# A change to a kernel

A Trainium2 kernel in Tile. Each change is traced through the code before it is run; then its result is given, and at the end why.

## The inputs

From the reference program:

~~~python
D_MODEL = 1024
BATCH = 1
SEQ = 256
DEPTH = 2
N_A_LAYERS = DEPTH // 2
N_B_LAYERS = DEPTH - N_A_LAYERS
N_DENSE = (DEPTH + 1) // 2
N_MOE = DEPTH // 2
CONV_K = 31
N_HEADS = 16
HEAD_DIM = D_MODEL // N_HEADS
MOBA_BLOCK = 256
MOBA_TOPK = 3
Q_CHUNK = 32
D_FF = ((8 * D_MODEL // 3 + 255) // 256) * 256
N_EXPERTS = 8
TOP_K_EXPERTS = 2
D_FF_EXPERT = 7 * D_MODEL // 2
ALPHA = (2.0 * DEPTH) ** 0.25
BETA = (8.0 * DEPTH) ** -0.25
LN_EPS = 1e-5
NEG_INF = -1e30
ADA_INIT = 0.5
kernel_name = "yoco_conformer_moba_deepnorm_moe"
_drawn_inputs = setup_inputs
def setup_inputs(seed: int = 0) -> dict:
    key = jax.random.key(seed)
    ks = jax.random.split(key, 32)
    D = D_MODEL
    def nrm(k, shape, std):
        return jax.random.normal(k, shape, dtype=jnp.float32) * std
    return {
        "x": nrm(ks[0], (BATCH, SEQ, D), 1.0),
        "c": nrm(ks[1], (BATCH, D), 1.0),
        "ada_w": nrm(ks[2], (DEPTH, D, 6 * D), ADA_INIT * D ** -0.5),
        "ada_b": nrm(ks[3], (DEPTH, 6 * D), 0.01),
        "ln_g": 1.0 + nrm(ks[4], (DEPTH, 2, D), 0.05),
        "ln_b": nrm(ks[5], (DEPTH, 2, D), 0.01),
        "conv_in_w": nrm(ks[6], (N_A_LAYERS, D, 2 * D), D ** -0.5),
        "conv_in_b": nrm(ks[7], (N_A_LAYERS, 2 * D), 0.01),
        "conv_dw_w": nrm(ks[8], (N_A_LAYERS, CONV_K, D), CONV_K ** -0.5),
        "conv_dw_b": nrm(ks[9], (N_A_LAYERS, D), 0.01),
        "conv_norm_g": 1.0 + nrm(ks[10], (N_A_LAYERS, D), 0.05),
        "conv_norm_b": nrm(ks[11], (N_A_LAYERS, D), 0.01),
        "conv_out_w": nrm(ks[12], (N_A_LAYERS, D, D), BETA * D ** -0.5),
        "conv_out_b": nrm(ks[13], (N_A_LAYERS, D), 0.01),
        "kv_ada_w": nrm(ks[14], (D, 2 * D), ADA_INIT * D ** -0.5),
        "kv_ada_b": nrm(ks[15], (2 * D,), 0.01),
        "w_kv": nrm(ks[16], (D, 2 * D), D ** -0.5),
        "w_q": nrm(ks[17], (N_B_LAYERS, D, D), D ** -0.5),
        "w_o": nrm(ks[18], (N_B_LAYERS, D, D), BETA * D ** -0.5),
        "ffn_w13": nrm(ks[19], (N_DENSE, D, 2 * D_FF), D ** -0.5),
        "ffn_w2": nrm(ks[20], (N_DENSE, D_FF, D), BETA * D_FF ** -0.5),
        "router_w": nrm(ks[21], (N_MOE, D, N_EXPERTS), D ** -0.5),
        "router_b": nrm(ks[22], (N_MOE, N_EXPERTS), 0.01),
        "moe_w13": nrm(ks[23], (N_MOE, N_EXPERTS, D, 2 * D_FF_EXPERT), D ** -0.5),
        "moe_w2": nrm(ks[24], (N_MOE, N_EXPERTS, D_FF_EXPERT, D), BETA * D_FF_EXPERT ** -0.5),
    }
def setup_inputs(seed=0):
    import zlib
    import numpy as np
    out = dict(_drawn_inputs(seed))
    spreads = {}
    factors = {'ada_b': 3.382,
     'conv_in_b': 5.185,
     'conv_dw_b': 4.795,
     'conv_norm_g': 2.732,
     'conv_norm_b': 20.804,
     'conv_out_b': 3.24,
     'kv_ada_b': 5.922,
     'router_b': 3.058}
    for name, (base, spread) in spreads.items():
        noise = np.random.default_rng([zlib.crc32(name.encode()), seed]).standard_normal(out[name].shape)
        drawn = base * np.exp(spread * noise) if base else spread * noise
        out[name] = jnp.asarray(drawn.astype(out[name].dtype))
    for name, factor in factors.items():
        out[name] = (out[name] * factor).astype(out[name].dtype)
    return out
~~~

## The kernel

This version passes the check below. Parts that the changes do not touch are left out, as marked.

~~~python
import math
from contextlib import ExitStack
import numpy as np
import concourse.bass as bass
import concourse.tile as tile
from concourse import mybir
from concourse.masks import make_identity
from concourse._compat import with_exitstack
F32 = mybir.dt.float32
F32R = mybir.dt.float32r
I32 = mybir.dt.int32
U32 = mybir.dt.uint32
AF = mybir.ActivationFunctionType
ALU = mybir.AluOpType
AX = mybir.AxisListType
P = 128
D = 1024
KB = D // P
S = 256
NT = S // P
CK = 31
H = 16
DH = 64
FF = 2816
NE = 8
FE = 3584
CAP = 128
ALPHA = (2.0 * 2) ** 0.25
EPS = 1e-5
SLOPES = [2.0 ** (-8.0 * (h + 1) / H) for h in range(H)]
MASKED = 2.56e32
_INS = ["x", "c", "ada_w", "ada_b", "ln_g", "ln_b", "conv_in_w", "conv_in_b", "conv_dw_w", "conv_dw_b",
        "conv_norm_g", "conv_norm_b", "conv_out_w", "conv_out_b", "kv_ada_w", "kv_ada_b", "w_kv", "w_q",
        "w_o", "ffn_w13", "ffn_w2", "router_w", "router_b", "moe_w13", "moe_w2"]
CONV_VECTOR = (((0, 0, CK), (2, 0, CK)), ((4, 0, CK), (5, 18, CK)))
CONV_POOL = ((1, 0, CK), (3, 0, CK), (5, 0, 18))
CONV_TENSOR = (6, 7)
@with_exitstack
def build(ctx: ExitStack, tc: tile.TileContext, a: dict, dbg: dict | None = None):
    nc = tc.nc
    cpool = ctx.enter_context(tc.tile_pool(name="cpool", bufs=1))
    wraw = ctx.enter_context(tc.tile_pool(name="wraw", bufs=6))
    wsp = ctx.enter_context(tc.tile_pool(name="wsp", bufs=3))
    act = ctx.enter_context(tc.tile_pool(name="act", bufs=1))
    tmp = ctx.enter_context(tc.tile_pool(name="tmp", bufs=2))
    small = ctx.enter_context(tc.tile_pool(name="small", bufs=2))
    psum = ctx.enter_context(tc.tile_pool(name="psum", bufs=4, space=bass.MemoryType.PSUM))
    def dump(name, ap):
        if dbg is not None and name in dbg:
            nc.sync.dma_start(dbg[name], ap)
    def after(*ins):
        stack = ExitStack()
        for i in ins:
            stack.enter_context(tc.issue_after(i.ins))
        return stack
    def mmps(name):
        return psum.tile([P, 512], F32, tag="mm", name=name, bufs=3)
    def accps(name):
        return psum.tile([P, 512], F32, tag="acc", name=name)
    def sideps(name):
        return psum.tile([P, 512], F32, tag="side", name=name, bufs=1)
    crows = small.tile([KB, P], F32, tag="crows", name="crows", bufs=1)
    nc.sync.dma_start(crows[:], a["c"][0].rearrange("(k p) -> k p", p=P))
    dwrows = tmp.tile([124, 2, P], F32, tag="g32", name="dwrows")
    nc.scalar.dma_start(dwrows[:], a["conv_dw_w"][0].rearrange("j (k p) -> (j k) p", p=P)
                        .rearrange("(u r) p -> r u p", u=2))
    ident = cpool.tile([P, P], F32, name="ident")
    make_identity(nc, ident)
    ones = cpool.tile([P, P], F32, name="ones")
    nc.gpsimd.memset(ones[:], 1.0)
    ps = mmps("ps_c")
    nc.tensor.transpose(ps[:, :KB], crows[:], ident[:KB, :KB])
    cact = cpool.tile([P, KB], F32, name="cact")
    nc.scalar.activation(cact[:], ps[:, :KB], AF.Sigmoid)
    nc.vector.tensor_tensor(cact[:], cact[:], ps[:, :KB], op=ALU.mult)
    crep = cpool.tile([P, KB, 32], F32, name="crep")
    nc.vector.tensor_copy(crep[:], cact[:, :, None].to_broadcast([P, KB, 32]))
    rows = tmp.tile([104, P], F32, tag="h32", name="rows")
# ... lines 79 to 85 left out
    dwT = cpool.tile([P, CK * KB], F32, name="dwT")
    ps = mmps("ps_dw")
# ... lines 88 to 90 left out
    C_IN_B, C_DW_B, C_NG, C_NB, C_LNG, C_LNB = 0, 16, 24, 32, 40, 72
    xtm = act.tile([P, NT, D], F32, tag="xtm", name="xtm")
    def columns():
        cols = cpool.tile([P, 104], F32, name="cols")
        ps = mmps("ps_cols")
        nc.tensor.transpose(ps[:, :104], rows[:], ident[:104, :104])
        nc.vector.tensor_copy(cols[:], ps[:, :104])
        return cols
    spare = {"e2_0_256": ("cd", 4), "eu0_1024_0": ("cd", 4), "eu0_1024_1": ("xtm", 1)}
    def load(src, shape, name, parts=1):
        if name in spare:
            tag, bufs = spare.pop(name)
            t = act.tile([P] + list(shape), F32, tag=tag, name=name, bufs=bufs)
        else:
            t = wraw.tile([P] + list(shape), F32, tag="raw", name=name)
        n = shape[0] // parts
        for i in range(parts):
            last_load[:] = [nc.sync.dma_start(t[:, i * n:(i + 1) * n], src[:, i * n:(i + 1) * n])]
        return t
    last_load = []
    last_split, last_mm, last_norm, last_gt = [], [], [], []
    def split(raw, shape, name, spare=False, parts=1):
        if spare:
            hi, lo = [act.tile([P] + list(shape), F32R, tag="cd", name=f"{name}_{u}", bufs=4) for u in "hl"]
        else:
            hi = wsp.tile([P] + list(shape), F32R, tag="whi", name=name + "_h")
            lo = wsp.tile([P] + list(shape), F32R, tag="wlo", name=name + "_l")
        n = shape[0] // parts
        for i in range(parts):
            ks = slice(i * n, (i + 1) * n)
            ia = nc.scalar.activation(hi[:, ks], raw[:, ks], AF.Copy)
            iv = nc.vector.tensor_tensor(lo[:, ks], raw[:, ks], hi[:, ks].bitcast(F32), op=ALU.subtract)
        last_split[:] = [ia, iv]
        return hi, lo
    def wtile(src, shape, name, spare=False, parts=1):
        return split(load(src, shape, name, parts), shape, name, spare, parts)
    def mm3(out, l, r, start, stop):
        (lh, ll), (rh, rl) = l, r
        nc.tensor.matmul(out, lh, rh, start=start, stop=False)
        nc.tensor.matmul(out, ll, rh, start=False, stop=False)
        return nc.tensor.matmul(out, lh, rl, start=False, stop=stop)
    class Ada:
        def __init__(self, w, b, name):
            self.w, self.b, self.name, self.k, self.raw = w, b, name, [0, 0], {}
            self.ps = sideps(name + "_ps")
        def fetch(self, h, n=KB // 2):
            for q in range(self.k[h], min(KB // 2, self.k[h] + n)):
                if (h, q) not in self.raw:
                    self.raw[h, q] = load(self.w[q * 2 * P:(q + 1) * 2 * P, h * D:(h + 1) * D]
                                          .rearrange("(j p) n -> p j n", p=P), [2, D], f"{self.name}_w{h}{q}",
                                              2 if (self.name, h, q) == ("e00", 0, 3) else 1)
        def step(self, h, n=KB // 2):
            self.fetch(h, n)
            for q in range(self.k[h], min(KB // 2, self.k[h] + n)):
                raw = self.raw.pop((h, q))
                for j in range(2):
                    for g in range(4):
                        nc.tensor.matmul(self.ps[32 * g:32 * g + 32, h * 256:(h + 1) * 256], crep[:, 2 * q + j, :],
                                         raw[:, j, g * 256:(g + 1) * 256], start=(q == 0 and j == 0),
                                         stop=(q == KB // 2 - 1 and j == 1))
            self.k[h] = min(KB // 2, self.k[h] + n)
        def done(self, h):
            self.step(h)
            bias = tmp.tile([P, 256], F32, tag="adab", name=f"{self.name}_b{h}", bufs=2)
            nc.sync.dma_start(bias[:], self.b[h * D:(h + 1) * D].rearrange("(g n) -> g n", g=4)[:, None, :]
                              .to_broadcast([4, 32, 256]))
            e = small.tile([P, 256], F32, tag="adae", name=f"{self.name}_e{h}", bufs=2)
            nc.vector.tensor_tensor(e[:], self.ps[:, h * 256:(h + 1) * 256], bias[:], op=ALU.add)
            return e
    def ada_cols(e, name):
        c = small.tile([P, KB], F32, tag="adac", name=name + "_c", bufs=9)
        ps = mmps(name + "_tr")
        for m in range(2):
            nc.tensor.transpose(ps[:, m * P:(m + 1) * P], e[:, m * P:(m + 1) * P], ident[:])
        nc.vector.tensor_copy(c[:].rearrange("p (g m) -> p g m", g=4),
                              ps[:, :2 * P].rearrange("p (m g r) -> p g m r", m=2, g=4)[:, :, :, 0])
        return c
    def row_parts(e, name):
        for g in range(4):
            ps = mmps(f"{name}_ps{g}")
            gs = slice(32 * g, 32 * g + 1)
            nc.tensor.matmul(ps[:, :256], ones[gs, :], e[gs, :], start=True, stop=True)
            yield slice(g * 256, (g + 1) * 256), ps[:, :256]
    def gate_row(e, name):
        r = act.tile([P, D], F32, tag="grow", name=name, bufs=1)
        for sl, ps in row_parts(e, name):
            nc.scalar.activation(r[:, sl], ps, AF.Copy, bias=1.0)
        return r
    def row_bcast(src, name, tag="row", bufs=2):
        r = act.tile([P, D], F32, tag=tag, name=name, bufs=bufs)
        nc.sync.dma_start(r[:], src[None, :].to_broadcast([P, D]))
        return r
    def affine(sc, sh, ln, name):
        A = small.tile([P, KB], F32, tag="affA", name=name + "_A", bufs=4)
        B = small.tile([P, KB], F32, tag="affB", name=name + "_B", bufs=4)
# ... lines 186 to 195 left out
    def pair8(name, tag, shape=(KB, S)):
        n = {"ab": 2, "cd": 4}[tag]
        return [act.tile([P] + list(shape), F32R, tag=tag, name=f"{name}_{u}", bufs=n) for u in "hl"]
    def to_dmajor(src, name):
        pss = [accps(f"{name}_tr{q}") for q in range(KB // 2)]
        for t in range(NT):
            for q in range(KB // 2):
                for j in range(2):
                    k = 2 * q + j
                    tr = nc.tensor.transpose(pss[q][:, j * S + t * P:j * S + (t + 1) * P],
                                             src[:, t, k * P:(k + 1) * P], ident[:])
        last_mm[:] = [tr]
        return pss
    def modulate(pss, aff, name, tag):
        (A, B), (hh, hl) = aff, pair8(name, tag)
        for q, ps in enumerate(pss):
            h32 = tmp.tile([P, 2, S], F32, tag="h32", name=f"{name}_f{q}")
            ks = slice(2 * q, 2 * q + 2)
            for j in range(2):
                k = 2 * q + j
                la = nc.scalar.activation(h32[:, j, :], ps[:, j * S:(j + 1) * S], AF.Identity,
                                          scale=A[:, k:k + 1], bias=B[:, k:k + 1])
            nc.vector.tensor_copy(hh[:, ks, :], h32[:])
            lv = nc.vector.tensor_tensor(hl[:, ks, :], h32[:], hh[:, ks, :].bitcast(F32), op=ALU.subtract)
        return (hh, hl), (la, lv)
    def rstd_of(var, name, n=1, out=None):
        w = small.tile([P, 3, n], F32, tag=f"lnw{n}", name=name + "_w")
# ... lines 223 to 236 left out
    def post_ln(acc, G, XB, name):
        xhat = XB if acc is None else act.tile([P, NT, D], F32, tag="big0", name=name)
        for t in range(NT):
            st = small.tile([P, 2, 6], F32, tag="bnst", name=f"{name}_st{t}")
# ... lines 241 to 246 left out
            mv = small.tile([P, 2], F32, tag="bnmv", name=f"{name}_mv{t}")
# ... lines 248 to 252 left out
    def ln_rows(ln):
        l, i = divmod(ln, 2)
        return row_bcast(a["ln_g"][l, i], f"lng{ln}"), row_bcast(a["ln_b"][l, i], f"lnb{ln}")
    def next_xb(xhat, rows, name):
        xb = act.tile([P, NT, D], F32, tag="xtm", name=name)
        g, b = rows
        for t in range(NT):
            for n in range(2):
                ns = slice(n * 512, (n + 1) * 512)
                nc.vector.scalar_tensor_tensor(xb[:, t, ns], xhat[:, t, ns], ALPHA, g[:, ns], op0=ALU.mult,
                                               op1=ALU.mult)
        for t in range(NT):
            for n in range(2):
                ns = slice(n * 512, (n + 1) * 512)
                nc.vector.scalar_tensor_tensor(xb[:, t, ns], b[:, ns], ALPHA, xb[:, t, ns], op0=ALU.mult, op1=ALU.add)
        return xb
    def rows_tm(acc, tiles, nrows):
        for t in range(NT):
            ts = slice(t * P, (t + 1) * P)
            for n in range(2):
                cs = slice(n * 512, (n + 1) * 512)
                for r0, (gh, gl, b0), (wh, wl) in tiles:
                    for j in range(2):
                        last_mm[:] = [mm3(acc[t][n][:], (gh[:, b0 + j, ts], gl[:, b0 + j, ts]), (wh[:, j, cs], wl[:, j, cs]),
                            r0 + j * P == 0, r0 + j * P == nrows - P)]
    def row_tile(w, r0, name, spare=False):
        return wtile(w[r0:r0 + 2 * P, :].rearrange("(k p) n -> p k n", p=P), [2, D], f"{name}{r0}", spare)
    def proj_tm(hT, w, name, behind=()):
        acc = [[accps(f"{name}_a{t}{n}") for n in range(2)] for t in range(NT)]
        tiles = [(q * 2 * P, (hT[0], hT[1], 2 * q), w[q] if isinstance(w, list) else row_tile(w, q * 2 * P, name))
                 for q in range(KB // 2)]
        for i, part in enumerate((tiles[:1], tiles[1:2], tiles[2:])):
            with after(*behind[i:i + 1]):
                rows_tm(acc, part, D)
        return acc
    def coltile(w, c0, width, q, name, parts=1):
        n = 2048 // width
        return wtile(w[q * n * P:(q + 1) * n * P, c0:c0 + width].rearrange("(k p) n -> p k n", p=P), [n, width],
                     f"{name}_{q}", parts=parts)
    def colchunk(w, c0, width, name, lead=(), parts=1):
        return list(lead) + [coltile(w, c0, width, q, name, parts) for q in range(len(lead), KB * width // 2048)]
    def dmajor(ps, tiles, hT):
        k0 = 0
        for wh, wl in tiles:
            n = wh.shape[1]
            for f in range(2 * len(ps)):
                out = ps[f // 2][:, f % 2 * S:(f % 2 + 1) * S]
                fs = slice(f * P, (f + 1) * P)
                for k in range(n):
                    mm3(out, (wh[:, k, fs], wl[:, k, fs]), (hT[0][:, k0 + k, :], hT[1][:, k0 + k, :]),
                        k0 + k == 0 and f % 2 == 0, k0 + k == KB - 1 and f % 2 == 1)
            k0 += n
    aw, ab = a["ada_w"], a["ada_b"]
    def ada_group(l, g, name):
        return Ada(aw[l, :, g * 2048:(g + 1) * 2048], ab[l, g * 2048:(g + 1) * 2048], name)
    dgs = {}
    def tap_w(i, j):
        return dwT[:, j * KB + i:j * KB + i + 1]
    def conv_diag(i, u):
        dgs[i, u] = act.tile([P, 16, P], F32, tag="cd", name=f"dg{i}_{u}", bufs=4)
        for j in range(16 * u, min(CK, 16 * u + 16)):
            nc.scalar.activation(dgs[i, u][:, j % 16, :], ident[:], AF.Copy, scale=tap_w(i, j))
    for i, u in ((CONV_TENSOR[0], 0), (CONV_TENSOR[0], 1), (CONV_TENSOR[1], 0)):
# ... lines 316 to 324 left out
    A, B = affine(c00c[:], c00h[:], None, "aff0")
    hT, behind = modulate(xps, (A, B), "h0", "ab")
    U = act.tile([P, KB, S + CK - 1], F32, tag="big0", name="U")
    nc.gpsimd.memset(U[:, :, 0:CK - 1], 0.0)
    dw = act.tile([P, KB, S], F32, tag="cd", name="dw", bufs=4)
    win = a["conv_in_w"][0]
    def conv_vector(grp):
        dst, ps = {}, [accps(f"cvv{i}") for i, _, _ in grp]
        for u, (i, j0, j1) in enumerate(grp):
            dst[i] = dw[:, i, :] if j0 == 0 else tmp.tile([P, S], F32, tag="g32", name=f"cp{i}")[:]
# ... lines 335 to 345 left out
    def conv_pool(i, j0, j1):
        nc.scalar.activation(dw[:, i, :], U[:, i, j0:j0 + S], AF.Identity, scale=tap_w(i, j0),
                             bias=cols[:, C_DW_B + i:C_DW_B + i + 1])
        for b0 in range(j0 + 1, j1, 4):
            pr = tmp.tile([P, 4, S], F32, tag="gm", name=f"pr{i}_{b0}")
            for j in range(b0, min(j1, b0 + 4)):
                nc.scalar.activation(pr[:, j - b0, :], U[:, i, j:j + S], AF.Copy, scale=tap_w(i, j))
                nc.gpsimd.tensor_tensor(dw[:, i, :], dw[:, i, :], pr[:, j - b0, :], op=ALU.add)
    def conv_tensor(i):
        ps = mmps(f"cv{i}")
        for j in range(CK):
            nc.tensor.matmul(ps[:, :S], dgs[i, j // 16][:, j % 16, :], U[:, i, j:j + S], start=(j == 0),
                             stop=(j == CK - 1))
        nc.scalar.activation(dw[:, i, :], ps[:, :S], AF.Identity, bias=cols[:, C_DW_B + i:C_DW_B + i + 1])
    for ch in range(4):
        with after(*(() if ch == 0 else behind)):
            wg = colchunk(win, D + ch * 256, 256, f"cig{ch}", parts=1 if ch else 2)
        ps = mmps(f"cgp{ch}")
        sg = tmp.tile([P, 2, S], F32, tag="h32", name=f"sg{ch}")
# ... lines 365 to 371 left out
        ps = mmps(f"cap{ch}")
# ... lines 373 to 380 left out
    parts = {}
# ... lines 382 to 399 left out
    bst = small.tile([P, NT, KB // 2, 6], F32, tag="cnst", name="cn_st", bufs=1)
    for i, k0 in enumerate((0, 2, 4, 6)):
        ps = mmps(f"cn_tr{k0}")
# ... lines 403 to 407 left out
    mv = small.tile([P, NT, 2], F32, tag="cnmv", name="cn_mv", bufs=1)
    for t in range(NT):
        nc.vector.bn_aggr(mv[:, t, :], bst[:, t])
    rn = small.tile([P, 2, NT], F32, tag="cnrn", name="cn_rn", bufs=1)
    rc = rstd_of(mv[:, :, 1], "cn", n=NT)
    dgm = tmp.tile([P, 2 * NT, P], F32, tag="g32", name="cn_dg")
# ... lines 414 to 429 left out
    for q in range(KB // 2):
        ks = slice(2 * q, 2 * q + 2)
# ... lines 432 to 434 left out
        z32 = tmp.tile([P, 2, S], F32, tag="h32", name=f"z{q}")
# ... lines 436 to 447 left out
    lead = [coltile(w13, 0, 512, 0, "fa0")]
# ... lines 449 to 453 left out
    ekv = Ada(a["kv_ada_w"], a["kv_ada_b"], "ekv")
# ... lines 455 to 462 left out
    def ffn_up(c0, width, lead=()):
        nb = width // P
        gt = act.tile([P, 2, nb, S], F32R, tag="cd", name=f"gt{c0}", bufs=4)
# ... lines 466 to 470 left out
        for q, ps in enumerate(pss):
            ss.append(tmp.tile([P, 512], F32, tag="h32", name=f"s{c0}_{q}"))
# ... lines 473 to 476 left out
        for q, ps in enumerate(pss):
            g = tmp.tile([P, 512], F32, tag="g32", name=f"g{c0}_{q}")
            nc.vector.tensor_tensor(g[:], ss[q][:], ps[:], op=ALU.mult)
            ghq = gh[:, 2 * q:2 * q + 2, :].rearrange("p k s -> p (k s)")
            nc.scalar.activation(ghq, g[:], AF.Copy)
            nc.vector.tensor_tensor(gl[:, 2 * q:2 * q + 2, :].rearrange("p k s -> p (k s)"), g[:],
                                    ghq.bitcast(F32), op=ALU.subtract)
        return [(c0 + 2 * q * P, (gh, gl, 2 * q)) for q in range(nb // 2)]
    def ffn_down(parts):
        rows_tm(acc, [(r0, b0, row_tile(w2, r0, "f2_")) for r0, b0 in parts], FF)
    pend = []
    for i, c0 in enumerate(range(0, FF, 512)):
        if i == 0:
            with after(last[1]):
                nxt = ffn_up(c0, 512, lead)
            with after(last_split[1]):
                xb = next_xb(xh0, lnr, "xb1")
            lnr = ln_rows(1)
        else:
            nxt = ffn_up(c0, min(512, FF - c0))
        if i == 0:
            G02 = gate_row(G02e, "G02")
        if i < 2:
            ekv.step(i)
        if i == 2:
            ckvh, ckvc = [ada_cols(ekv.done(h), f"ckv{h}") for h in range(2)]
            e10 = ada_group(1, 0, "e10")
        if i in (3, 4):
            e10.step(i - 3)
        if i == 4:
            c10h, c10c = [ada_cols(e10.done(h), f"c10{h}") for h in range(2)]
            e11 = ada_group(1, 1, "e11")
        while len(pend) > 1:
            ffn_down([pend.pop(0)])
        pend += nxt
    while len(pend) > 2:
        ffn_down([pend.pop(0)])
    ffn_down(pend)
    wkv, wq, wo = a["w_kv"], a["w_q"][0], a["w_o"][0]
    lead = [coltile(wq, 0, 512, 0, "qk0q")]
    e11.fetch(0)
    e11.fetch(1)
    with after(*last_mm):
        e11.step(0)
    xh1 = post_ln(acc, G02, xb, "xh1")
    dump("xh1", xh1[:])
    aq, akv = affine(c10c[:], c10h[:], 1, "affq"), affine(ckvc[:], ckvh[:], 1, "affkv")
    pss = to_dmajor(xh1, "x2")
    with after(*last_mm):
        e11.step(1)
    hq, last = modulate(pss, aq, "hq", "cd")
    with after(*last):
        lead.append(coltile(wq, 0, 512, 1, "qk0q"))
    hkv, last = modulate(pss, akv, "hkv", "ab")
    qT = act.tile([P, KB, S], F32, tag="big0", name="qT")
    kT = act.tile([P, KB, S], F32, tag="cd", name="kT", bufs=4)
    V = act.tile([P, NT, D], F32, tag="cd", name="V", bufs=4)
# ... lines 534 to 549 left out
    SP = [(0, P), (P, P + S)]
    dist = act.tile([P, P + S], F32, tag="dist", name="dist")
# ... lines 552 to 557 left out
    def scores(hb, bank):
        sc = act.tile([P, 2, P + S], F32, tag="cd", name=f"sc{hb}", bufs=4)
        mx = small.tile([P, NT, 2], F32, tag="mx", name=f"mx{hb}")
        sm = small.tile([P, NT, 2], F32, tag="sm", name=f"sm{hb}")
        for u in range(2):
            us = slice(u * DH, (u + 1) * DH)
            pss = bank(f"pss{hb}_{u}")
            for t, (c0, c1) in enumerate(SP):
                nc.tensor.matmul(pss[:, c0:c1], qT[us, hb, t * P:(t + 1) * P], kT[us, hb, :c1 - c0],
                                 start=True, stop=True)
            nc.vector.scalar_tensor_tensor(sc[:, u, :], dist[:], -SLOPES[2 * hb + u], pss[:, :P + S],
                                           op0=ALU.mult, op1=ALU.add)
        for t, (c0, c1) in enumerate(SP):
            nc.vector.tensor_reduce(mx[:, t, :], sc[:, :, c0:c1], axis=AX.X, op=ALU.max, negate=True)
            for u in range(2):
                nc.scalar.activation(sc[:, u, c0:c1], sc[:, u, c0:c1], AF.Exp, bias=mx[:, t, u:u + 1],
                                     accum_out=sm[:, t, u:u + 1])
        nc.vector.reciprocal(sm[:], sm[:])
        for t, (c0, c1) in enumerate(SP):
            for u in range(2):
                nc.vector.tensor_scalar(sc[:, u, c0:c1], sc[:, u, c0:c1], sm[:, t, u:u + 1], None, op0=ALU.mult)
        return sc
    scs = {hb: scores(hb, mmps) for hb in range(2)}
    acc = proj_tm(hkv, wkv[:, D:2 * D], "vproj")
    e12 = ada_group(1, 2, "e12")
    c12c = ada_cols(e12.done(0), "c12c")
    for t in range(NT):
        for n in range(2):
            nc.scalar.activation(V[:, t, n * 512:(n + 1) * 512], acc[t][n][:], AF.Copy)
    oh, ol = pair8("o", "ab")
    pvs = []
    for hb in range(KB):
        sc = scs.pop(hb)
        pso = mmps(f"pso{hb}")
        PT = tmp.tile([P, 2, S + P], F32, tag="gm", name=f"PT{hb}")
        psT = [mmps(f"psT{hb}_{u}") for u in range(2)]
        for u in range(2):
            for t, (c0, c1) in enumerate(SP):
                for kt in range(t + 1):
                    d0 = t * P if kt == 0 else S
                    nc.tensor.transpose(psT[u][:, d0:d0 + P], sc[:, u, c0 + kt * P:c0 + (kt + 1) * P], ident[:])
            nc.scalar.activation(PT[:, u, :], psT[u][:, :S + P], AF.Copy)
        for u in range(2):
            us = slice(u * DH, (u + 1) * DH)
            vs = slice((2 * hb + u) * DH, (2 * hb + u + 1) * DH)
            nc.tensor.matmul(pso[us, 0:S], V[:, 0, vs], PT[:, u, 0:S], start=True, stop=False)
            pvs.append(nc.tensor.matmul(pso[us, P:S], V[:, 1, vs], PT[:, u, S:S + P], start=False, stop=True))
        nc.scalar.activation(oh[:, hb, :], pso[:, :S], AF.Copy)
        nc.vector.tensor_tensor(ol[:, hb, :], pso[:, :S], oh[:, hb, :].bitcast(F32), op=ALU.subtract)
        if hb + 2 < KB:
            scs[hb + 2] = scores(hb + 2, accps)
    acc = proj_tm((oh, ol), wo, "wo", [pvs[0], pvs[0], pvs[-1]])
    lead = [coltile(a["moe_w13"][0, 0], 0, 512, 0, "eu0_0")]
    sel = cpool.tile([P, NE], F32, name="sel")
# ... lines 612 to 614 left out
    rw = act.tile([P, KB, 32], F32, tag="dist", name="rw")
    nc.gpsimd.memset(rw[:], 0.0)
    nc.sync.dma_start(rw[:, :, :NE], a["router_w"][0].rearrange("(k p) e -> p k e", p=P))
    rb = act.tile([P, NE], F32, tag="rb", name="rb")
    nc.sync.dma_start(rb[:], a["router_b"][0][None, :].to_broadcast([P, NE]))
    ioe = small.tile([P, CAP], F32, tag="ioe", name="ioe", bufs=1)
    nc.gpsimd.iota(ioe[:], pattern=[[1, CAP]], base=0, channel_multiplier=0, allow_small_or_imprecise_dtypes=True)
    tri = cpool.tile([P, P], F32, name="tri")
    nc.gpsimd.affine_select(out=tri[:], in_=ones[:], pattern=[[1, P]], compare_op=ALU.is_gt, fill=0.0, base=0,
                            channel_multiplier=-1)
    xh2 = post_ln(acc, G11, xb, "xh2")
    dump("xh2", xh2[:])
    with after(*last_mm):
        e12.step(1)
    pss = to_dmajor(xh2, "x3")
    A, B = affine(c12c[:], c11h[:], 2, "aff3")
    psl = mmps("logits")
    for q, ps in enumerate(pss):
        h32 = tmp.tile([P, 2, S], F32, tag="h32", name=f"r_f{q}")
        for j in range(2):
            k = 2 * q + j
            if j == 0:
                la = nc.scalar.activation(h32[:, j, :], ps[:, j * S:(j + 1) * S], AF.Identity, scale=A[:, k:k + 1],
                                          bias=B[:, k:k + 1])
            else:
                lv = nc.vector.tensor_scalar(h32[:, j, :], ps[:, j * S:(j + 1) * S], A[:, k:k + 1], B[:, k:k + 1],
                                             op0=ALU.mult, op1=ALU.add)
            g = k % 4
            nc.tensor.matmul(psl[32 * g:32 * g + 32, :S], rw[:, k, :], h32[:, j, :], start=(k < 4), stop=(k >= 4))
    lgT = tmp.tile([P, S], F32, tag="g32", name="lgT")
    nc.scalar.activation(lgT[:], psl[:, :S], AF.Copy)
    psl = mmps("logits_t")
    for t in range(NT):
        nc.tensor.matmul(psl[:, t * NE:(t + 1) * NE], lgT[:, t * P:(t + 1) * P], sel[:], start=True, stop=True)
    xgh, xgl = pair8("xg", "ab", (NT, D))
    for t in range(NT):
        with after(*([la] if t else [])):
            nc.scalar.activation(xgh[:, t, :], xh2[:, t, :], AF.Copy)
            nc.gpsimd.tensor_tensor(xgl[:, t, :], xh2[:, t, :], xgh[:, t, :].bitcast(F32), op=ALU.subtract)
    lg = small.tile([P, NT, NE], F32, tag="lg", name="lg", bufs=1)
    nc.vector.tensor_tensor(lg[:], psl[:, :NT * NE].rearrange("p (t e) -> p t e", t=NT),
                            rb[:, None, :].to_broadcast([P, NT, NE]), op=ALU.add)
    dump("lg", lg[:])
    top = small.tile([P, NT, 8], F32, tag="top", name="top", bufs=1)
    tix = small.tile([P, NT, 8], U32, tag="tix", name="tix", bufs=1)
# ... lines 660 to 662 left out
    tif = small.tile([P, NT, 2], F32, tag="tif", name="tif", bufs=1)
    nc.vector.tensor_copy(tif[:], tix[:, :, 0:2])
    pick = small.tile([P, NT, 2, NE], F32, tag="pick", name="pick", bufs=1)
    nc.vector.tensor_tensor(pick[:], ioe[:, None, None, :NE].to_broadcast([P, NT, 2, NE]),
                            tif[:, :, :, None].to_broadcast([P, NT, 2, NE]), op=ALU.is_equal)
    M = small.tile([P, NT, NE], F32, tag="M", name="M", bufs=1)
    nc.vector.tensor_tensor(M[:], pick[:, :, 0, :], pick[:, :, 1, :], op=ALU.add)
    psp = mmps("pos")
# ... lines 671 to 673 left out
    m1 = small.tile([P, NT, NE], F32, tag="m1", name="m1", bufs=1)
    nc.vector.tensor_scalar(m1[:], M[:], -4096.0, 4096.0, op0=ALU.mult, op1=ALU.add)
    pos = small.tile([P, NT, NE], F32, tag="pos", name="pos", bufs=1)
    last_pos = nc.vector.tensor_tensor(pos[:], m1[:], psp[:, 0:2 * NE].rearrange("p (t e) -> p t e", t=NT), op=ALU.add)
    pos2 = small.tile([P, NT, NE], F32, tag="pos2", name="pos2", bufs=1)
    gates = small.tile([P, NT, NE], F32, tag="gates", name="gates", bufs=1)
    cmi = small.tile([P, 1], I32, tag="cmi", name="cmi", bufs=1)
    w01 = small.tile([P, 2, NT], F32, tag="w01", name="w01", bufs=1)
    nc.vector.tensor_tensor(w01[:, 1, :], top[:, :, 1], top[:, :, 0], op=ALU.subtract)
    nc.scalar.activation(w01[:, 1, :], w01[:, 1, :], AF.Exp)
    def route_rest():
        nc.vector.tensor_scalar(w01[:, 0, :], w01[:, 1, :], 1.0, None, op0=ALU.add)
        nc.vector.reciprocal(w01[:, 0, :], w01[:, 0, :])
        nc.vector.tensor_tensor(w01[:, 1, :], w01[:, 1, :], w01[:, 0, :], op=ALU.mult)
        for t in range(NT):
            nc.vector.tensor_scalar(gates[:, t, :], pick[:, t, 0, :], w01[:, 0, t:t + 1], None, op0=ALU.mult)
            nc.vector.scalar_tensor_tensor(gates[:, t, :], pick[:, t, 1, :], w01[:, 1, t:t + 1], gates[:, t, :],
                                           op0=ALU.mult, op1=ALU.add)
        nc.vector.tensor_scalar(pos2[:], pos[:], -float(CAP), None, op0=ALU.add)
        psn = mmps("cnt")
        nc.tensor.matmul(psn[:, 0:NE], ones[:], M[:, 0, :], start=True, stop=False)
        nc.tensor.matmul(psn[:, 0:NE], ones[:], M[:, 1, :], start=False, stop=True)
        cmax = small.tile([P, 1], F32, tag="cmax", name="cmax", bufs=1)
        nc.vector.tensor_reduce(cmax[:], psn[:, 0:NE], axis=AX.X, op=ALU.max)
        nc.vector.tensor_copy(cmi[:], cmax[:])
    class Gather:
        def __init__(self, e0, n, posx, name):
            self.n, self.name = n, name
            self.oneh = tmp.tile([P, NT, n, CAP], F32R, tag="oneh", name=name + "_P", bufs=1)
            for t in range(NT):
                for i in range(n):
                    self.last = nc.vector.tensor_scalar(self.oneh[:, t, i, :], ioe[:], posx[:, t, e0 + i:e0 + i + 1],
                                                        None, op0=ALU.is_equal)
            self.xe = [act.tile([P, 2, KB, CAP], F32R, tag="cd", name=f"{name}_x{i}", bufs=4) for i in range(n)]
            self.pt = [act.tile([P, S], F32R, tag="pt", name=f"{name}_pt{i}", bufs=4) for i in range(n)]
        def block(self, k, bank=mmps):
            n, w = self.n, self.n * CAP
            ps = bank(f"{self.name}_ps{k}")
            for t in range(NT):
                for u, src in enumerate((xgh, xgl)):
                    nc.tensor.matmul(ps[:, :w], src[:, t, k * P:(k + 1) * P],
                                     self.oneh[:, t].rearrange("p n c -> p (n c)"),
                                     start=(t == 0 and u == 0), stop=(t == NT - 1 and u == 1))
            x32 = tmp.tile([P, n, CAP], F32, tag="h32", name=f"{self.name}_f{k}")
            nc.scalar.activation(x32[:].rearrange("p n c -> p (n c)"), ps[:, :w], AF.Identity, scale=A[:, k:k + 1],
                                 bias=B[:, k:k + 1])
            for i in range(n):
                hi = self.xe[i][:, 0, k, :]
                nc.vector.tensor_copy(hi, x32[:, i, :])
                self.last = nc.vector.tensor_tensor(self.xe[i][:, 1, k, :], x32[:, i, :], hi.bitcast(F32),
                                                    op=ALU.subtract)
        def transposes(self):
            for i in range(self.n):
                ps = sideps(f"{self.name}_pt{i}")
                for t in range(NT):
                    nc.tensor.transpose(ps[:, t * P:(t + 1) * P], self.oneh[:, t, i, :].bitcast(F32), ident[:])
                nc.scalar.activation(self.pt[i][:], ps[:, :S], AF.Copy)
        def result(self):
            return [(x[:, 0], x[:, 1], p) for x, p in zip(self.xe, self.pt)]
    def exp_up(e, j, xe, lead=()):
        w = a["moe_w13"][0, e]
        ps = []
        for c0 in (j * 512, FE + j * 512):
            wt = colchunk(w, c0, 512, f"eu{e}_{c0}", lead)
            lead = ()
            ps.append(mmps(f"eup{e}_{c0}"))
            for k in range(KB):
                wh, wl = wt[k // 4]
                last_mm[:] = [mm3(ps[-1][:], (xe[0][:, k, :], xe[1][:, k, :]), (wh[:, k % 4, :], wl[:, k % 4, :]), k == 0,
                                   k == KB - 1)]
        pa, pb = ps
        s = tmp.tile([P, 512], F32, tag="h32", name=f"es{e}_{j}")
        g = tmp.tile([P, 512], F32, tag="g32", name=f"eg{e}_{j}")
        nc.scalar.activation(s[:], pa[:], AF.Silu)
        nc.vector.tensor_tensor(g[:], s[:], pb[:], op=ALU.mult)
        pt = sideps(f"ept{e}_{j}")
        for m in range(4):
            nc.tensor.transpose(pt[:, m * P:(m + 1) * P], g[:, m * P:(m + 1) * P], ident[:])
        gt = tmp.tile([P, 2, 4, CAP], F32R, tag="gm", name=f"egt{e}_{j}")
        gh, gl = gt[:, 0], gt[:, 1]
        ghf = gh.rearrange("p m c -> p (m c)")
        ia = nc.scalar.activation(ghf, pt[:], AF.Copy)
        iv = nc.vector.tensor_tensor(gl.rearrange("p m c -> p (m c)"), pt[:], ghf.bitcast(F32), op=ALU.subtract)
        last_gt[:] = [ia, iv]
        return e, j, gh, gl
    oacc = {}
    def exp_down(e, j, gh, gl):
        if j == 0:
            oacc[e] = [accps(f"eo{e}_{n}") for n in range(2)]
        o = oacc[e]
        w = a["moe_w2"][0, e]
        if e == NE - 1 and j == FE // 512 - 1:
            for n in range(2):
                src = w[j * 512:(j + 1) * 512, n * 512:(n + 1) * 512].rearrange("(k p) n -> p k n", p=P)
                parts = [(0, 4)] if n == 0 else [(0, 2), (2, 4)]
                name = f"e2_{e}_last{n}"
                raw = wraw.tile([P, 4, 512], F32, tag="raw", name=name)
                hi = wsp.tile([P, 4, 512], F32R, tag="whi", name=name + "_h")
                lo = wsp.tile([P, 4, 512], F32R, tag="wlo", name=name + "_l")
                for k0, k1 in parts:
                    nc.sync.dma_start(raw[:, k0:k1], src[:, k0:k1])
                for k0, k1 in parts:
                    with after(*last_gt[1 - n:]):
                        nc.scalar.activation(hi[:, k0:k1], raw[:, k0:k1], AF.Copy)
                        nc.vector.tensor_tensor(lo[:, k0:k1], raw[:, k0:k1], hi[:, k0:k1].bitcast(F32),
                                                op=ALU.subtract)
                for u, (x, y) in enumerate(((gh, hi), (gl, hi), (gh, lo))):
                    for m in range(4):
                        nc.tensor.matmul(o[n][:], x[:, m, :], y[:, m, :], start=False, stop=u == 2 and m == 3)
            return
        for q in range(2):
            r0 = j * 512 + q * 256
            wh, wl = wtile(w[r0:r0 + 256, :].rearrange("(k p) n -> p k n", p=P), [2, D], f"e2_{e}_{r0}")
            for jj in range(2):
                m = 2 * q + jj
                for n in range(2):
                    ns = slice(n * 512, (n + 1) * 512)
                    mm3(o[n][:], (gh[:, m, :], gl[:, m, :]), (wh[:, jj, ns], wl[:, jj, ns]),
                        j == 0 and m == 0, j == FE // 512 - 1 and m == 3)
    def weigh(e):
        o = oacc.pop(e)
        om = act.tile([P, 2, 2, 512], F32R, tag="big0", name=f"om{e}")
        for n in range(2):
            ns = slice(n * 512, (n + 1) * 512)
            og = tmp.tile([P, 512], F32, tag="g32", name=f"og{e}_{n}")
            nc.vector.tensor_tensor(og[:], o[n][:], G12[:, ns], op=ALU.mult)
            nc.scalar.activation(om[:, n, 0, :], og[:], AF.Copy)
            nc.vector.tensor_tensor(om[:, n, 1, :], og[:], om[:, n, 0, :].bitcast(F32), op=ALU.subtract)
        return om
    def combine(e, om, pt, n):
        ns = slice(n * 512, (n + 1) * 512)
        for t in range(NT):
            ps = mmps(f"cb{e}_{n}{t}")
            nc.tensor.matmul(ps[:], pt[:, t * P:(t + 1) * P], om[:, n, 0, :], start=True, stop=False)
            nc.tensor.matmul(ps[:], pt[:, t * P:(t + 1) * P], om[:, n, 1, :], start=False, stop=True)
            onto(e, ps, t, ns)
    def onto(e, ps, t, ns):
        nc.vector.scalar_tensor_tensor(xb[:, t, ns], ps[:], gates[:, t, e:e + 1], xb[:, t, ns], op0=ALU.mult,
                                       op1=ALU.add)
    def finish(e, pt):
        o = oacc.pop(e)
        for n in range(2):
            ns = slice(n * 512, (n + 1) * 512)
            og = tmp.tile([P, 512], F32, tag="g32", name=f"og{e}_{n}")
            nc.vector.tensor_tensor(og[:], o[n][:], G12[:, ns], op=ALU.mult)
            for t in range(NT):
                ps = mmps(f"cb{e}_{n}{t}")
                nc.tensor.matmul(ps[:], pt[:, t * P:(t + 1) * P].bitcast(F32), og[:], start=True, stop=True)
                onto(e, ps, t, ns)
    def experts(posx, name, lead=None, first=None, fin=None):
        gat = Gather(0, 2, posx, f"{name}0")
        hot = gat.last
        for k in range(KB):
            gat.block(k, accps)
        xes = gat.result()
        pend = None
        for e in range(NE):
            for j in range(FE // 512):
                if first is not None and e == 0 and 1 <= j < 4:
                    first[j - 1]()
                if e == j == 0 and first is not None:
                    with after(hot):
                        lead.append(coltile(a["moe_w13"][0, 0], 0, 512, 1, "eu0_0"))
                    with after(gat.last):
                        nxt = exp_up(e, j, xes[e], lead)
                    with after(gat.last, *last_mm):
                        gat.transposes()
                else:
                    nxt = exp_up(e, j, xes[e])
                    if e == j == 0:
                        gat.transposes()
                if e > 0 and j in (2, 3) and first is not None:
                    combine(e - 1, om, xes[e - 1][2], j - 2)
                if pend is not None:
                    exp_down(*pend)
                if e > 0 and j == 0:
                    if first is not None:
                        om = weigh(e - 1)
                    else:
                        finish(e - 1, xes[e - 1][2])
                pend = nxt
                if e % 2 and e < NE - 1:
                    if j == 1:
                        gat = Gather(e + 1, 2, posx, f"{name}{e + 1}")
                    elif 2 <= j < 6:
                        gat.block(2 * j - 4)
                        gat.block(2 * j - 3)
                    elif j == 6:
                        gat.transposes()
                        xes += gat.result()
                if e == NE - 1 and j == 0 and fin is not None:
                    fin()
        exp_down(*pend)
        finish(NE - 1, xes[NE - 1][2])
    fin = []
    def fin_rows():
        fin.append(row_bcast(a["ln_g"][1, 1], "fin_g"))
        fin.append(row_bcast(a["ln_b"][1, 1], "fin_b"))
    G12 = None
    def gate2():
        nonlocal G12
        G12 = gate_row(e12.done(1), "G12")
    def resid():
        nonlocal xb
        xb = next_xb(xh2, lnr, "xb3")
    experts(pos, "g", lead, (route_rest, gate2, resid), fin_rows)
    g, b = fin
    mvf = small.tile([P, NT, 2], F32, tag="mvf", name="mvf", bufs=1)
    rf = small.tile([P, NT], F32, tag="rf", name="rf", bufs=1)
    xo = act.tile([P, NT, D], F32, tag="big0", name="xo")
    def final_norm(name):
        for t in range(NT):
            st = small.tile([P, 2, 6], F32, tag="bnst", name=f"{name}_st{t}")
            for n in range(2):
                nc.vector.bn_stats(st[:, n, :], xb[:, t, n * 512:(n + 1) * 512])
            nc.vector.bn_aggr(mvf[:, t, :], st[:])
        rstd_of(mvf[:, :, 1], name, NT, rf[:])
        for t in range(NT):
            for n in range(2):
                ns = slice(n * 512, (n + 1) * 512)
                nc.vector.scalar_tensor_tensor(xo[:, t, ns], xb[:, t, ns], mvf[:, t, 0:1], g[:, ns], op0=ALU.subtract,
                                               op1=ALU.mult)
    final_norm("xo")
    nmax = nc.values_load(cmi[0:1, 0:1], min_val=0, max_val=S)
    with tc.If(nmax > CAP):
        experts(pos2, "v")
        final_norm("xov")
    for t in range(NT):
# ... lines 902 to 906 left out
def kernel(**inputs):
# ... lines 908 to 914 left out
    for name in _INS:
        v = _np.ascontiguousarray(inputs[name])
        arrays[f"in_{name}_dram"] = v
        args[name] = nc.dram_tensor(f"in_{name}_dram", v.shape, _mybir.dt.from_np(v.dtype), kind="ExternalInput").ap()
    args["out"] = nc.dram_tensor("out_0_dram", (1, S, D), F32, kind="ExternalOutput").ap()
# ... lines 920 to 924 left out
~~~

## The check

Each version is built for the chip and then run in the instruction-level simulator with its race detector on. The run must end, and the outputs must be finite and agree with the reference within bounds. A version can fail by a data race, a semaphore race, a deadlock, NaN or inf, wrong values, a read of memory that it has not written, or a refusal by the build. The simulator fills memory that was never written with NaN and refuses most reads of bytes that still belong to an earlier tile. Tile gives a tile its slot at its first write; tiles of one tag take their slots in the order in which the code first writes them, while other ready work may be reordered; a deadlock over slots is found when the kernel is built. The race detector takes semaphore waits and drains, with what follows from them, as order. Queue order serves between TensorE's matmuls and transposes, except in the row-tile case below; on another engine it does not order a compute instruction's write after an earlier compute instruction's read, whatever the distance. It also counts as data races, when nothing orders them, two engines on one PSUM bank and 32-partition quadrant, reads included; two matmuls from different row tiles of one tiling mode into one bank and quadrant; and two Pool instructions in which different Q7 cores both read or both write the same 16 partitions, the cores being counted from each operand's start partition. A wait on an engine's compute instruction covers its earlier compute instructions. Most reads of SBUF or PSUM bytes last written under another tensor's name are refused, padding included.

## Change 1, to the kernel above

~~~diff
--- before.py
+++ after.py
@@ -109,7 +109,7 @@
         return t
     last_load = []
     last_split, last_mm, last_norm, last_gt = [], [], [], []
-    def split(raw, shape, name, spare=False, parts=1):
+    def split(raw, shape, name, spare=False, parts=1, gates=()):
         if spare:
             hi, lo = [act.tile([P] + list(shape), F32R, tag="cd", name=f"{name}_{u}", bufs=4) for u in "hl"]
         else:
@@ -118,12 +118,13 @@
         n = shape[0] // parts
         for i in range(parts):
             ks = slice(i * n, (i + 1) * n)
-            ia = nc.scalar.activation(hi[:, ks], raw[:, ks], AF.Copy)
-            iv = nc.vector.tensor_tensor(lo[:, ks], raw[:, ks], hi[:, ks].bitcast(F32), op=ALU.subtract)
+            with after(*(gates[i] if gates else ())):
+                ia = nc.scalar.activation(hi[:, ks], raw[:, ks], AF.Copy)
+                iv = nc.vector.tensor_tensor(lo[:, ks], raw[:, ks], hi[:, ks].bitcast(F32), op=ALU.subtract)
         last_split[:] = [ia, iv]
         return hi, lo
-    def wtile(src, shape, name, spare=False, parts=1):
-        return split(load(src, shape, name, parts), shape, name, spare, parts)
+    def wtile(src, shape, name, spare=False, parts=1, gates=()):
+        return split(load(src, shape, name, 1 if gates else parts), shape, name, spare, parts, gates)
     def mm3(out, l, r, start, stop):
         (lh, ll), (rh, rl) = l, r
         nc.tensor.matmul(out, lh, rh, start=start, stop=False)
@@ -131,7 +132,7 @@
         return nc.tensor.matmul(out, lh, rl, start=False, stop=stop)
     class Ada:
         def __init__(self, w, b, name):
-            self.w, self.b, self.name, self.k, self.raw = w, b, name, [0, 0], {}
+            self.w, self.b, self.name, self.k, self.raw, self.sum = w, b, name, [0, 0], {}, {}
             self.ps = sideps(name + "_ps")
         def fetch(self, h, n=KB // 2):
             for q in range(self.k[h], min(KB // 2, self.k[h] + n)):
@@ -149,8 +150,26 @@
                                          raw[:, j, g * 256:(g + 1) * 256], start=(q == 0 and j == 0),
                                          stop=(q == KB // 2 - 1 and j == 1))
             self.k[h] = min(KB // 2, self.k[h] + n)
+        def vstep(self, h, n=KB // 2):
+            self.fetch(h, n)
+            for q in range(self.k[h], min(KB // 2, self.k[h] + n)):
+                raw = self.raw.pop((h, q))
+                for j in range(2):
+                    w, c = raw[:, j, :], cact[:, 2 * q + j:2 * q + j + 1]
+                    if h not in self.sum:
+                        self.sum[h] = tmp.tile([P, D], F32, tag="gm", name=f"{self.name}_s{h}"), q
+                        nc.vector.tensor_scalar(self.sum[h][0][:], w, c, None, op0=ALU.mult)
+                    else:
+                        s = self.sum[h][0]
+                        nc.vector.scalar_tensor_tensor(s[:], w, c, s[:], op0=ALU.mult, op1=ALU.add)
+            self.k[h] = min(KB // 2, self.k[h] + n)
         def done(self, h):
             self.step(h)
+            if h in self.sum:
+                s, q = self.sum.pop(h)
+                for g in range(4):
+                    nc.tensor.matmul(self.ps[32 * g:32 * g + 32, h * 256:(h + 1) * 256], ones[:, :32],
+                                     s[:, g * 256:(g + 1) * 256], start=(q == 0), stop=True)
             bias = tmp.tile([P, 256], F32, tag="adab", name=f"{self.name}_b{h}", bufs=2)
             nc.sync.dma_start(bias[:], self.b[h * D:(h + 1) * D].rearrange("(g n) -> g n", g=4)[:, None, :]
                               .to_broadcast([4, 32, 256]))
@@ -285,10 +304,13 @@
             with after(*behind[i:i + 1]):
                 rows_tm(acc, part, D)
         return acc
-    def coltile(w, c0, width, q, name, parts=1):
+    def coltile(w, c0, width, q, name, parts=1, gates=()):
+        if f"{name}_{q}" in early:
+            return early.pop(f"{name}_{q}")
         n = 2048 // width
         return wtile(w[q * n * P:(q + 1) * n * P, c0:c0 + width].rearrange("(k p) n -> p k n", p=P), [n, width],
-                     f"{name}_{q}", parts=parts)
+                     f"{name}_{q}", parts=parts, gates=gates)
+    early = {}
     def colchunk(w, c0, width, name, lead=(), parts=1):
         return list(lead) + [coltile(w, c0, width, q, name, parts) for q in range(len(lead), KB * width // 2048)]
     def dmajor(ps, tiles, hT):
@@ -497,12 +519,12 @@
         if i == 0:
             G02 = gate_row(G02e, "G02")
         if i < 2:
-            ekv.step(i)
+            ekv.vstep(i)
         if i == 2:
             ckvh, ckvc = [ada_cols(ekv.done(h), f"ckv{h}") for h in range(2)]
             e10 = ada_group(1, 0, "e10")
         if i in (3, 4):
-            e10.step(i - 3)
+            e10.vstep(i - 3)
         if i == 4:
             c10h, c10c = [ada_cols(e10.done(h), f"c10{h}") for h in range(2)]
             e11 = ada_group(1, 1, "e11")
@@ -580,6 +602,7 @@
     scs = {hb: scores(hb, mmps) for hb in range(2)}
     acc = proj_tm(hkv, wkv[:, D:2 * D], "vproj")
     e12 = ada_group(1, 2, "e12")
+    e12.vstep(0)
     c12c = ada_cols(e12.done(0), "c12c")
     for t in range(NT):
         for n in range(2):
@@ -641,6 +664,7 @@
                                              op0=ALU.mult, op1=ALU.add)
             g = k % 4
             nc.tensor.matmul(psl[32 * g:32 * g + 32, :S], rw[:, k, :], h32[:, j, :], start=(k < 4), stop=(k >= 4))
+    lead.append(coltile(a["moe_w13"][0, 0], 0, 512, 1, "eu0_0", 2, [last_norm, [lv]]))
     lgT = tmp.tile([P, S], F32, tag="g32", name="lgT")
     nc.scalar.activation(lgT[:], psl[:, :S], AF.Copy)
     psl = mmps("logits_t")
@@ -696,6 +720,7 @@
         cmax = small.tile([P, 1], F32, tag="cmax", name="cmax", bufs=1)
         nc.vector.tensor_reduce(cmax[:], psn[:, 0:NE], axis=AX.X, op=ALU.max)
         nc.vector.tensor_copy(cmi[:], cmax[:])
+    e12_1 = e12.done(1)
     class Gather:
         def __init__(self, e0, n, posx, name):
             self.n, self.name = n, name
@@ -754,7 +779,7 @@
         ghf = gh.rearrange("p m c -> p (m c)")
         ia = nc.scalar.activation(ghf, pt[:], AF.Copy)
         iv = nc.vector.tensor_tensor(gl.rearrange("p m c -> p (m c)"), pt[:], ghf.bitcast(F32), op=ALU.subtract)
-        last_gt[:] = [ia, iv]
+        last_gt[:] = [ia, iv] + last_gt[:2]
         return e, j, gh, gl
     oacc = {}
     def exp_down(e, j, gh, gl):
@@ -773,7 +798,7 @@
                 for k0, k1 in parts:
                     nc.sync.dma_start(raw[:, k0:k1], src[:, k0:k1])
                 for k0, k1 in parts:
-                    with after(*last_gt[1 - n:]):
+                    with after(*last_gt[1 - n:2]):
                         nc.scalar.activation(hi[:, k0:k1], raw[:, k0:k1], AF.Copy)
                         nc.vector.tensor_tensor(lo[:, k0:k1], raw[:, k0:k1], hi[:, k0:k1].bitcast(F32),
                                                 op=ALU.subtract)
@@ -829,11 +854,12 @@
         pend = None
         for e in range(NE):
             for j in range(FE // 512):
-                if first is not None and e == 0 and 1 <= j < 4:
-                    first[j - 1]()
+                if first is not None and (e, j) in first:
+                    with after(*(last_gt[2:] if j > 1 else ())):
+                        first[e, j]()
                 if e == j == 0 and first is not None:
                     with after(hot):
-                        lead.append(coltile(a["moe_w13"][0, 0], 0, 512, 1, "eu0_0"))
+                        early["eu0_3584_0"] = coltile(a["moe_w13"][0, 0], FE, 512, 0, "eu0_3584")
                     with after(gat.last):
                         nxt = exp_up(e, j, xes[e], lead)
                     with after(gat.last, *last_mm):
@@ -854,7 +880,8 @@
                 pend = nxt
                 if e % 2 and e < NE - 1:
                     if j == 1:
-                        gat = Gather(e + 1, 2, posx, f"{name}{e + 1}")
+                        with after(*last_gt[2:]):
+                            gat = Gather(e + 1, 2, posx, f"{name}{e + 1}")
                     elif 2 <= j < 6:
                         gat.block(2 * j - 4)
                         gat.block(2 * j - 3)
@@ -872,11 +899,11 @@
     G12 = None
     def gate2():
         nonlocal G12
-        G12 = gate_row(e12.done(1), "G12")
+        G12 = gate_row(e12_1, "G12")
     def resid():
         nonlocal xb
         xb = next_xb(xh2, lnr, "xb3")
-    experts(pos, "g", lead, (route_rest, gate2, resid), fin_rows)
+    experts(pos, "g", lead, {(0, 1): route_rest, (0, 4): gate2, (0, 5): resid}, fin_rows)
     g, b = fin
     mvf = small.tile([P, NT, 2], F32, tag="mvf", name="mvf", bufs=1)
     rf = small.tile([P, NT], F32, tag="rf", name="rf", bufs=1)
~~~

### Trace

1. The hunks, in order.
- `split`/`wtile`: new `gates`; each part is issued under `after(*gates[i])`. Tags `whi`/`wlo` (3 slots each), `raw` (6).
- `Ada`: new `self.sum`, new `vstep` (Vector multiply-accumulate into a `tmp` tile, tag `gm`), and `done` adds four matmuls into `self.ps` (tag `side`, 1 bank).
- `coltile`: looks up `early`; `early = {}`.
- FFN loop: `ekv.step`/`e10.step` become `vstep`. `e12.vstep(0)` comes before `e12.done(0)`.
- Second tile of `eu0_0` is appended after the router loop, `parts=2`, gates `[last_norm, [lv]]`.
- `e12_1 = e12.done(1)` moves ahead of `Gather`.
- `last_gt` holds four entries; the last down block slices `[1 - n:2]`.
- `experts`: `first` is a dict, calls under `after(*last_gt[2:])`; `early["eu0_3584_0"]`; later `Gather` under `after`.
- `gate2` at (0,4), `resid` at (0,5).

2. Does `vstep` compute the same number? For `e10.vstep(0)`, q = 0, j = 0 is the first trip: `tensor_scalar(self.sum[h][0][:], w, c, ...)` writes all 1024 columns of s. The seven further trips there run `scalar_tensor_tensor(s[:], w, c, s[:], mult, add)`. Column `2*q+j` of `cact` runs 0 to 7 there, the same index `crep[:, 2 * q + j, :]` uses. Row p of that s then holds the sum over eight blocks of w times c. `ones[:, :32]` as stationary sums over the 128 partitions and repeats the result on 32 output partitions. The bank receives what `step` put there, up to fp32 rounding.

3. Is the accumulation flag right? `done` first calls `self.step(h)`; `k[h]` is 4, so the range is empty and `fetch` loads nothing. Then, for `e10`, `start=(q == 0)` with stored q = 0 gives True, `stop=True`. Each of the four quadrants there gets one matmul with start. The Trainium skill's PSUM page says such a matmul clears written bits over the bank and quadrant, not the data. `done(1)` on the same bank clears bits of columns 0:256, but nothing accumulates there afterwards, so its sums stay. For `e12`, `step(1)` opens h = 1 later with its own start; the h = 0 group is already complete.

4. Row tiles: the operands cover all 128 partitions, so only the column tile (32g) differs, in different quadrants. No two row tiles meet in the bank. Vector reads of `self.ps` in `done` follow the matmuls by tracked dependency.

5. Operands of `vstep`: `raw` and s are fp32 SBUF tiles starting at partition 0, `c` a [P,1] fp32 column of `cact`. `cact` lives in `cpool` and is finished before any Ada. Exact in-place s is elementwise at the same address. Legal for Vector. `w` is written by the load under `raw`'s own name.

6. `gm` slots: s is 1024 × 4 = 4096 bytes; `pr` is 4 × 256 × 4 = 4096. The slot size is unchanged. Two slots: `ekv` s0 at i = 0 and s1 at i = 1, both freed by the `done` matmuls at i = 2. `e10` s0 at i = 3, s1 at i = 4, freed at i = 4. `e12` s0, then `PT0`, `PT1`. No printed `gm` tile lies between a sum and its `done` that the `done` needs. `ffn_up` is partly left out; even a `gm` tile there would only wait for matmuls that depend on nothing of it.

7. Can `e12.vstep(0)` stall the attention? It needs four `raw` slots after the vproj tiles, which are freed by splits, and the `side` bank only at `done(0)`. The `ada_cols` read frees nothing it needs itself. `PT1` waits for s to be read by four matmuls whose inputs are ready. No cycle.

8. Does the `side` bank now deadlock? Order is `e12_ps`, then `gat.transposes`' tiles, then `ept`. The last reader of `e12_ps` is the `tensor_tensor` in `done(1)`, now traced before `experts`, so the first `transposes` depends only on earlier code. `e12.step(1)` is traced above it. The tile `e` (tag `adae`, 2 slots) stays until (0,4), and no later `adae` is requested.

9. Does `lead` still hold two tiles, the right ones? `lead = [coltile(... 0 ...)]`, then `lead.append(coltile(..., 1, "eu0_0", 2, [last_norm, [lv]]))`. Shape [4,512], `parts=2` gives n = 2: ks 0:2 and 2:4 cover all rows. `load` uses one DMA. `gates` has two entries, i = 0, 1, in range. `lv` is set in the router loop at j = 1. The lines that fill `last_norm` are left out; an empty list would add no edge. `colchunk` then has `range(2, 2)`.

10. Is the early tile consumed exactly once? Its key is "eu0_3584_0"; inside the storing call the key is absent, so it loads columns 3584:4096. `exp_up(0, 0)` makes name `eu0_3584` with c0 = FE + 0 = 3584, and q = 0 pops it; q = 1 is fresh. In the "v" pass the key is gone, so no tile from outside the `If` is reused.

11. `whi`/`wlo` with three slots: `eu0_0_0`, `eu0_0_1`, `eu0_3584_0` are all held, and the fourth, `eu0_3584_1`, needs `eu0_0_0` freed. The matmuls on `eu0_0_0` come first, into their own `mm` bank, and need only the gathered `xe`. The gather uses `accps` banks and `h32`, no `wsp` slot. It closes. For `raw`: `eu0_0_0`, four `e12` tiles, `eu0_0_1` make six; the seventh follows the first split.

12. `last_gt[2:]`: at (0,4) the list has entries of `exp_up(0,3)`, then (0,2), so the edges go to `exp_up(0,2)`. At (0,5) they go to (0,3). For `Gather` at e = 1, j = 1 they go to (1,0). All are earlier in code. In the "v" pass, by (1,1) the entries belong to that pass. The final down block: `[1:2]` is `[iv]` and `[0:2]` is `[ia, iv]`, the former values.

13. Late `gate2` and `resid`: who reads first? `G12` is first read by `weigh(0)` at (1,0); it is written at (0,4). `xb3` is first read by `combine` at (1,2); it is written at (0,5). `gates` comes from `route_rest` at (0,1). Tag `xtm`, one slot: the old `xb`, then `eu0_1024_1` in `exp_up(0,2)`, then `xb3` at (0,5), the same order as before. `om` takes `big0` at (1,0), after `resid` has read `xh2`. `lnr` holds the `row` tiles until (0,5); the next `row` tiles are `fin_rows` at e = 7.

14. `gate2`'s banks: four `mm` tiles come between those of `exp_up(0,3)` and (0,4). Their readers, the scalar copies, wait for `ia` of (0,2), whose inputs come earlier still. No loop.

15. Weighing: no fault is established. The riskiest new access is s in a `gm` slot, held across FFN chunks; the matmuls in `done` at i = 2 and i = 4 close it. Next is `e12_ps` on the single `side` bank, closed by `e12_1 = e12.done(1)` standing ahead of the first `transposes`. Residual risk lies in the left-out `last_norm` lines and in scheduler slot order. The forecast is a pass.

Verdict before the run: it passes the check (chance of passing: 86 in 100).

### Result

The version passed the check.

## Why change 1 passed

A near version deadlocked:

~~~text
DeadlockException: Deadlock detected!
Tile fin_g_11695 (needed by I-11696, InstDMACopy from kernel.py::181) is waiting for a slot of tag 'row' of pool 'act' (bufs=2); all of that tag's slots are held by lnb2_3932, lng2_3930.
Tile ept0_0_5173 (needed by I-5174, InstMatmult from kernel.py::751) is waiting for a slot of tag 'side' of pool 'psum' (bufs=1); all of that tag's slots are held by e12_ps_4361.
Tile eg0_2_5402 (needed by I-5404, InstTensorTensor from kernel.py::748) is waiting for a slot of tag 'g32' of pool 'tmp' (bufs=2); all of that tag's slots are held by eg0_0_5170, eg0_1_5278.
[cut]
~~~

From that version to this one (the hunks that bear on the fault; 11 others are left out):

~~~diff
--- before.py
+++ after.py
@@ -697,4 +721,5 @@
         nc.vector.tensor_reduce(cmax[:], psn[:, 0:NE], axis=AX.X, op=ALU.max)
         nc.vector.tensor_copy(cmi[:], cmax[:])
+    e12_1 = e12.done(1)
     class Gather:
         def __init__(self, e0, n, posx, name):
@@ -831,9 +856,9 @@
             for j in range(FE // 512):
                 if first is not None and (e, j) in first:
-                    with after(*last_gt):
+                    with after(*(last_gt[2:] if j > 1 else ())):
                         first[e, j]()
                 if e == j == 0 and first is not None:
                     with after(hot):
-                        lead.append(coltile(a["moe_w13"][0, 0], 0, 512, 1, "eu0_0"))
+                        early["eu0_3584_0"] = coltile(a["moe_w13"][0, 0], FE, 512, 0, "eu0_3584")
                     with after(gat.last):
                         nxt = exp_up(e, j, xes[e], lead)
@@ -875,9 +900,9 @@
     def gate2():
         nonlocal G12
-        G12 = gate_row(e12.done(1), "G12")
+        G12 = gate_row(e12_1, "G12")
     def resid():
         nonlocal xb
         xb = next_xb(xh2, lnr, "xb3")
-    experts(pos, "g", lead, {(0, 1): route_rest, (0, 4): gate2, (0, 6): resid}, fin_rows)
+    experts(pos, "g", lead, {(0, 1): route_rest, (0, 4): gate2, (0, 5): resid}, fin_rows)
     g, b = fin
     mvf = small.tile([P, NT, 2], F32, tag="mvf", name="mvf", bufs=1)
~~~

The tightest place is the single `side` PSUM slot (`bufs=1`), which `e12_ps` holds until the last read of it, in `e12.done(1)`. Here `e12_1 = e12.done(1)` stands before `Gather` and outside any `after`, so that read depends only on earlier work. The slot then passes to `ept0_0`, the first later `side` tile.

In the near version `done(1)` ran inside `gate2` at `(0, 4)`, under `with after(*last_gt)`. `last_gt` then named `ia` and `iv` of `exp_up(0, 3)`, so the Vector read of `e12_ps` stood behind that `iv`. That `iv` reads `ept0_3`, which comes after `ept0_0` on the one slot, and `ept0_0` could not be first written until `e12_ps` was released. That is a cycle, and the message shows its second half: `ept0_0_5173` waits for `side`, held by `e12_ps_4361`. `eg0_2` is stuck behind `eg0_0` and `eg0_1`, which await those transposes. `fin_g` waits for the rows `lng2` and `lnb2`, likely because `resid` never ran.

`last_gt[2:]` alone would still point at `exp_up(0, 2)`, so by the code the moved `done(1)` is what cures it (that mix not run). In the starting kernel `gate2` also called `e12.done(1)` after `exp_up(0, 0)` and `exp_up(0, 1)`, but no `after` edge held the read back. The rule comes from the code's slot count and edges, confirmed by the message.

On a chip. No chip run of this version is shown, and a pass in the simulator leaves that open.

The trace in hindsight. The forecast was right, and step 8 decided it: it names the one `side` bank and the `done(1)` read now traced ahead of `experts`. Step 8 is false in "then `gat.transposes`' tiles, then `ept`": `exp_up(0, 0)` is called before the first `gat.transposes()`, so `ept0_0` comes first, as the message also shows. Its conclusion survives, since the read precedes both. Steps 12 and 14 count the edges correctly: at `(0, 4)`, `last_gt[2:]` names `exp_up(0, 2)`. Step 15 ranks the `gm` sum above the `side` slot, though the near version broke on the slot. Steps 6 and 9 touched left-out lines (`ffn_up`, the filling of `last_norm`); the pass settles both doubts for this build and simulator run.

To carry over. When a change adds `issue_after` edges to a read of a tile in a one-slot tag, check whether the instruction waited for itself needs a later tile of that tag; if so, as long as both tiles share that one slot, the read must be issued outside those edges.
